# A change to a kernel

A Trainium2 kernel in raw Bass. Each change is traced through the code before it is run; then its result is given, and at the end why.

## The inputs

From the reference program:

~~~python
D_MODEL = 1024
BATCH = 1
SEQ = 1024
DEPTH = 1
D_MIX = D_MODEL
HEAD_DIM = 64
N_Q_HEADS = 8
N_KV_HEADS = 2
Q_PER_KV = N_Q_HEADS // N_KV_HEADS
D_ATTN = N_Q_HEADS * HEAD_DIM
D_CONV = D_MIX - D_ATTN
CONV_WIDTH = 31
WINDOW = 128
BLOCK = 128
N_BUCKETS = 32
MAX_EXACT = N_BUCKETS // 2
MAX_DISTANCE = 128
D_FF = int(math.ceil(8 * D_MODEL / 3 / 256) * 256)
EPS = 1e-6
D_Q = N_Q_HEADS * HEAD_DIM
D_KV = N_KV_HEADS * HEAD_DIM
D_IN = D_Q + 2 * D_KV + 2 * D_CONV
CHUNK = 64
Q_BLOCK = 128
MEM_LEN = 256
MLA_HEADS = 4
MLA_Q_RANK = 256
MLA_KV_RANK = 128
MLA_NOPE = 64
MLA_ROPE = 32
MLA_V = 128
ROPE_THETA = 10000.0
FOX_HEADS = 4
FOX_DIM = 64
CHK_HEADS = 4
CHK_DIM = 64
CHK_LEFT = 8
BAND = (CHK_LEFT + 1) * CHUNK
REL_MAX = 128
REL_SIZE = (CHUNK - 1) + REL_MAX + 1
A_WIDTH = MLA_HEADS * MLA_V
B_WIDTH = FOX_HEADS * FOX_DIM
C_WIDTH = CHK_HEADS * CHK_DIM
MIX_WIDTH = A_WIDTH + B_WIDTH + C_WIDTH
IN_WIDTH = sum(IN_SIZES)
CROSS_HEADS = 4
CROSS_DIM = 128
def setup_inputs(seed=0):
    out = dict(first_inputs(seed))
    for name, value in second_inputs(seed + 1).items():
        if name != "x":
            out[name + "_2"] = value
    return out
def setup_inputs(seed=0):
    import zlib
    import numpy as np
    out = dict(_drawn_inputs(seed))
    spreads = {}
    factors = {'attn_sinks': 8.0,
     'q_norm_2': 6.653,
     'norm_cross_2': 8.0,
     'norm_mem_2': 8.0,
     'norm_ffn_2': 2.757}
    for name, (base, spread) in spreads.items():
        noise = np.random.default_rng([zlib.crc32(name.encode()), seed]).standard_normal(out[name].shape)
        drawn = base * np.exp(spread * noise) if base else spread * noise
        out[name] = jnp.asarray(drawn.astype(out[name].dtype))
    for name, factor in factors.items():
        out[name] = (out[name] * factor).astype(out[name].dtype)
    return out
~~~

## The kernel

This version passes the check below. Parts that the changes do not touch are left out, as marked.

~~~python
import math
from contextlib import ExitStack
import numpy as np
import concourse.bass as bass
from concourse import mybir
F32 = mybir.dt.float32
F32R = mybir.dt.float32r
ACT = mybir.ActivationFunctionType
ALU = mybir.AluOpType
AX = mybir.AxisListType
S = 1024
D = 1024
NT = 8
# ... lines 14 to 19 left out
KB = 1024
# ... lines 21 to 41 left out
    def wait_ge(self, signal, key):
        if self.counting:
            return
        value = signal.at[key]
        if self.met.get(signal.sem.name, 0) < value:
            self.met[signal.sem.name] = value
            self.e.wait_ge(signal.sem, value)
    def ends(self, stage):
        self.stage_end[stage] = self.newest
# ... lines 51 to 80 left out
def weight_chunks(I, t2):
    plan, first = [], {}
# ... lines 83 to 113 left out
        first[name] = len(plan)
# ... lines 115 to 128 left out
    first["mem_k"] = len(plan)
    for m in range(4):
        cols(w_ckv, 128 * m)
    first["mem_v"] = len(plan)
# ... lines 133 to 146 left out
    first["narrow"] = len(plan)
    for i in range(0, 8, 2):
        rows(w_in2, [i, i + 1], [(0, 416), (1184, 1188)])
    first["fv"] = len(plan)
# ... lines 151 to 169 left out
    first["co"] = len(plan)
# ... lines 171 to 188 left out
def build(nc, ctx, I, out_dram):
    BASE = 16512
    off = {"stage": BASE, "wh": BASE + 8 * KB, "wl": BASE + (8 + 4 * RING) * KB}
    off["ah"] = off["wl"] + 4 * RING * KB
    off["al"] = off["ah"] + 32 * KB
    off["extra"] = SCRATCH + 128
    off["sg"] = off["al"] + 32 * KB
    off["big"] = off["sg"] + 4 * KB
    off["small"] = off["big"] + 88 * KB
    def sb(name, shape, at, dt=F32):
        return nc.alloc_sbuf_tensor_at(name, shape, dt, offset=at)
    def big(name, shape, kb, dt=F32):
        return sb(name, shape, off["big"] + int(kb * KB), dt)
    P = ctx.enter_context(nc.psum_tensor("P", [128, 8, 512], F32))
    PF = P[:, :, :].rearrange("p b n -> p (b n)")
    stage = [sb(f"stage{i}", [128, 1024], off["stage"] + 4 * KB * i) for i in range(2)]
    WH = [sb(f"wh{i}", [128, 1024], off["wh"] + 4 * KB * i, F32R) for i in range(RING)]
    WL = [sb(f"wl{i}", [128, 1024], off["wl"] + 4 * KB * i, F32R) for i in range(RING)]
    WS = [sb(f"ws{i}", [128, 1024], off["wl"] + 4 * KB * i) for i in range(RING)]
# ... lines 208 to 210 left out
    SG = [sb(f"sg{i}", [128, 512], off["sg"] + 2 * KB * i) for i in range(2)]
# ... lines 212 to 220 left out
    PE, AC, DV, PL = Port(), Port(), Port(), Port()
    SP = Port()
# ... lines 223 to 227 left out
    mm, tp, sc, pv = (signal(PE, "pe_" + n) for n in ("products", "transposes", "scores", "values"))
    wh, ah, cp, ex, sq, gl = (signal(AC, "act_" + n) for n in (
# ... lines 230 to 247 left out
    signals = [mm, tp, sc, pv, wh, ah, cp, ex, sq, gl, al, ev, xn, res, mx, sm, tap, zf, wd, wl, rs, ro, pz, ws, l_const,
# ... lines 249 to 265 left out
    plan, first = weight_chunks(I, t2_dram)
# ... lines 267 to 311 left out
        for before in ring_before[user]:
# ... lines 313 to 335 left out
        before = slot_before[n]
# ... lines 337 to 356 left out
    def send_to(c):
        e = AC.e
        while sent[0] < min(c + 1, len(plan)):
            n = sent[0]
            if in_sevens(n)[0] is None and in_downs(n)[0] is None:
                AC.wait_ge(l_stage[place(n)], n)
                ring_free(AC, (None, n))
                e.activation(WH[n % RING][:, 0:plan[n][0]], stage[place(n)][:, 0:plan[n][0]], ACT.Copy).then_inc(*wh.up(n))
            sent[0] += 1
    def low_half(port, n, sig):
        w = plan[n][0]
        port.wait_ge(wh, n)
        port.e.tensor_tensor(WL[n % RING][:, 0:w], stage[place(n)][:, 0:w], WH[n % RING][:, 0:w].bitcast(F32),
                             ALU.subtract).then_inc(*sig.up(n))
    def low_to(c):
        while lowered[0] < min(c + 1, len(plan)):
            n = lowered[0]
            if n not in lows_by_dve and in_sevens(n)[0] is None and in_downs(n)[0] is None:
                low_half(PL, n, wl)
            lowered[0] += 1
# ... lines 377 to 425 left out
    def columns_group(key, i, th, c, b, freed, rows, nk=8, last=1):
# ... lines 427 to 835 left out
    def mixer1_loads():
# ... lines 837 to 843 left out
        load_to(first["mem_k"] + 2)
# ... lines 845 to 951 left out
        mixed, first, second = [], list(first), list(second)
# ... lines 953 to 1181 left out
    def mixer1_pool():
        x_root(0)
        x_root(1)
        low_to(0)
        for t in range(2, 8):
            x_root(t)
        low_to(4)
# ... lines 1189 to 1196 left out
    MH = sb("mh", [128, 8, 256], off["ah"] + 16 * KB, F32R)
    ML = sb("ml", [128, 8, 256], off["al"] + 16 * KB, F32R)
    mem_sq = sb("mem_sq", [128, 1024], off["ah"] + 16 * KB)
    memx = [sb(f"memx{i}", [128, 1024], off["ah"] + (24 + 4 * i) * KB) for i in range(2)]
    gmem = sb("gmem", [128, 1024], off["al"] + 24 * KB)
    xk_out = sb("xk_out", [128, 4, 256], off["al"] + 28 * KB)
    xv_out = sb("xv_out", [128, 2, 512], off["ah"] + 24 * KB)
    yc1 = [big(f"yc1_{i}", [128, 512], 36 + 2 * i) for i in range(NT)]
    swa = [(n, g) for n in range(NT) for g in range(4)]
    N1 = len(swa)
    conv_at = (21, 22, 23, 24, 25, 26, 27, 28)
    TAPS_AT = {12: 2, 13: 3, 14: 4, **dict.fromkeys(range(15, 21), 5)}
    NORM_BY_DVE = 5
    def conv_step(i):
        return [tb for tb, at in enumerate(conv_at) if at == i]
    def swa_steps():
        for i in range(N1 + 3):
            if i >= 9 and i % 4 == 1:
                yield i, ("swa", i // 4 - 2)
            if 8 <= i <= 11:
                yield i, ("mem", (i - 8) // 2, i % 2)
            if 13 <= i <= 16:
                yield i, ("xk", i - 13)
            if i in (18, 20):
                yield i, ("xv", (i - 18) // 2)
            for tb in conv_step(i):
                yield i, ("yc", tb)
        yield N1 + 3, ("swa", 7)
# ... lines 1225 to 1231 stand in the diff
    def swa_rows(n):
        at = 128 + 48 * (n % 3)
        return [col(at + 8 * i, 8) for i in range(6)]
    def conv_cols(tb):
        at = 280 + 10 * (tb % 4)
        return col(at, 6), col(at + 6, 2), col(at + 8), col(at + 9), col(272 + tb)
    def mem_cols(i):
        return [col(320 + 3 * i + j) for j in range(3)]
    def mem_loads():
        e = SP.e
        after(SP, "q3")
        for i in range(2):
            e.dma_start(memx[i][:, :], I["mem_2"][0][128 * i:128 * i + 128, :]).then_inc(*l_mem.up(("x", i)))
        e.dma_start(gmem[:, :], I["norm_mem_2"][0].partition_broadcast(128)).then_inc(*l_mem.up("all"))
        load_to(first["out"] + 1)
        for t in range(2):
            SP.wait_ge(cp, ("xv", t))
        e.dma_start(kv_dram[0], xk_out[:, :, :].rearrange("p a b -> p (a b)")).then_inc(*l_kv.up("k"))
        e.dma_start(kv_dram[1], xv_out[:, :, :].rearrange("p a b -> p (a b)")).then_inc(*l_kv.up("all"))
    def swa_pe():
        e = PE.e
        def scores(i):
            n, g = swa[i]
            W, b = swa_width(i), i % 2
            claim(b, mx, ("swa", i))
# ... lines 1257 to 1263 left out
            ins.then_inc(*sc.up(("swa", i)))
        def turns(i):
# ... lines 1266 to 1268 left out
            PE.wait_ge(ex, ("swa", i))
# ... lines 1270 to 1273 left out
            ins.then_inc(*tp.up(("swa", i)))
        def values(i):
            n, g = swa[i]
# ... lines 1277 to 1288 left out
            ins.then_inc(*pv.up(("swa", i)))
# ... lines 1290 to 1310 left out
        def mem_key(m):
            c, b = first["mem_k"] + m, SWA_BANK["xk", m]
# ... lines 1313 to 1321 left out
        def mem_value(t):
            b = SWA_BANK["xv", t]
            claim(b, cp, ("xv", t))
            for i in range(8):
                c, ii = first["mem_v"] + i // 2, i % 2
# ... lines 1327 to 1330 left out
            for q in range(4):
                chunk_done[first["mem_v"] + q] = (mm, ("xv", 1))
        for i in range(N1 + 3):
            if i < N1:
                scores(i)
            if 2 <= i <= N1 + 1:
# ... lines 1337 to 1339 left out
            if i >= 9 and i % 4 == 1:
                o_turn(i // 4 - 2)
# ... lines 1342 to 1349 left out
            for c in Z_AT.get(i, ()):
                z_turn(0, c)
    def o1s(n):
        return SG[n % 2]
    def swa_on_dve(i):
        return (i % 2 == 0 and i > 22) or i in (4, 5, N1 - 1)
# ... lines 1356 to 1358 left out
    def swa_act():
        e = AC.e
        def turned(i):
            if not swa_on_dve(i):
                AC.wait_ge(tp, ("swa", i))
                if i >= 2:
                    AC.wait_ge(pv, ("swa", i - 2))
                out, in_ = swa_pt_view(i)
                e.activation(out, in_, ACT.Copy).then_inc(*cp.up(("swa_pt", i)))
        def exps(i):
            n, g = swa[i]
            W, s = swa_width(i), s1[i % 3]
            rsum, esum, nm, es = swa_rows(n)[0:4]
            AC.wait_ge(mx, ("swa", i))
# ... lines 1373 to 1375 left out
            ins.then_inc(*ex.up(("swa", i)))
# ... lines 1377 to 1379 left out
        for i in range(N1 + 3):
            if 2 <= i <= N1 + 1:
                turned(i - 2)
            if i < N1:
# ... lines 1384 to 1386 left out
            if i == N1 - 1:
# ... lines 1388 to 1420 left out
            if i >= N1:
                z_act(0, i - N1)
        z_act(0, 3)
        AC.ends("swa")
    def swa_dve():
        e = DV.e
        def turned(i):
            if swa_on_dve(i):
                DV.wait_ge(tp, ("swa", i))
                DV.wait_ge(pv, ("swa", i - 2))
                out, in_ = swa_pt_view(i)
                e.tensor_copy(out, in_).then_inc(*ev.up(("swa_pt", i)))
        def outputs(n):
            rsum, esum = swa_rows(n)[0:2]
            den, rden = swa_rows(n)[4:6]
            DV.wait_ge(ex, ("swa", 4 * n + 3))
# ... lines 1437 to 1441 left out
            DV.wait_ge(pv, ("swa", 4 * n + 3))
            if n >= 2:
                DV.wait_ge(tp, (("swa", n - 2), 0))
# ... lines 1445 to 1447 left out
        def maxima(i):
            n, g = swa[i]
            W, b, s = swa_width(i), i % 2, s1[i % 3]
            nm, es = swa_rows(n)[2:4]
            DV.wait_ge(sc, ("swa", i))
            DV.wait_ge(l_b1, "all")
            DV.wait_ge(sm, "nsink")
            if i >= 3:
                DV.wait_ge(tp, ("swa", i - 3))
            elif i < 2:
                DV.wait_ge(tp, ("v1", 1))
            for j in range(2):
                ins = e.tensor_tensor_reduce(out=s[:, j, 0:W], in0=P[:, b, 256 * j:256 * j + W],
                                             in1=b1[:, 2 * g + j, 256 - W:256], scale=1.0,
                                             scalar=nsink[:, 2 * g + j:2 * g + j + 1], op0=ALU.add, op1=ALU.min,
                                             accum_out=nm[:, 2 * g + j:2 * g + j + 1])
            ins.then_inc(*mx.up(("swa", i)))
            if g == 3:
                DV.wait_ge(mx, ("swa", i))
                e.tensor_tensor(es, nm, sinks[:, :], ALU.add).then_inc(*sm.up(("swa_es", n)))
        def conv_stat(tb):
            bs, mv = conv_cols(tb)[0:2]
            DV.wait_ge(cp, ("yc", tb))
            e.bn_stats(bs, yc1[tb][:, :]).then_inc(*sm.up(("bn", tb)))
            DV.wait_ge(sm, ("bn", tb))
            e.bn_aggr(mv, bs).then_inc(*sm.up(("mv", tb)))
        for i in range(N1 + 3):
            if i < N1:
# ... lines 1476 to 1481 stand in the diff
                e.tensor_tensor(ML[:, 4 * g:4 * g + 4, 128 * k:128 * k + 128],
# ... lines 1483 to 1489 stand in the diff
            for tb in conv_step(i - 1):
                conv_stat(tb)
            for tb in conv_step(i - 3):
                if tb >= NORM_BY_DVE:
                    DV.wait_ge(ro, ("yc", tb))
                    e.tensor_scalar(yc1[tb][:, :], yc1[tb][:, :], conv_cols(tb)[3], conv_cols(tb)[4], ALU.mult,
                                    ALU.add).then_inc(*ev.up(("yn", tb)))
            if i in (7, 8):
                k = i - 7
                DV.wait_ge(rs, ("mem", k))
                e.scalar_tensor_tensor(memx[k][:, :], memx[k][:, :], mem_cols(k)[2], gmem[:, :], ALU.mult,
                                       ALU.mult).then_inc(*xn.up(("mem", k)))
            some_taps(2 * len(taps) if i == max(TAPS_AT) else TAPS_AT.get(i, 0))
# ... lines 1503 to 1515 stand in the diff
            if i in (5, 6):
                s, v, r = mem_cols(i - 5)
                inverse_rms(s, epsc[:, 0:1], v, r, ("mem", i - 5), (sq, ("mem", i - 5)))
            if i in SEND_AT and i >= 20:
                low_to(SEND_AT[i])
            for tb in conv_step(i - 1):
                bs, mv, v, r, d = conv_cols(tb)
                inverse_rms(mv[:, 1:2], epsc[:, 0:1], v, r, ("yc", tb), (sm, ("mv", tb)))
                PL.wait_ge(rs, ("yc", tb))
                PL.e.tensor_tensor(v, mv[:, 0:1], r, ALU.mult).then_inc(*ro.up(("ym", tb)))
                PL.wait_ge(ro, ("ym", tb))
                PL.e.tensor_tensor(d, epsc[:, 1:2], v, ALU.subtract).then_inc(*ro.up(("yc", tb)))
        PL.ends("swa")
    ZH = big("zh", [128, 4, 1024], 0, F32R)
    ZL = big("zl", [128, 4, 1024], 16, F32R)
    ZS = [big(f"zs{c}", [128, 512], 68.5 + 2 * c) for c in range(4)]
    LN_BANKS = ((2, 0, 1, 3), (5, 6, 7, 0))
    Z_AT = {N1: (0,), N1 + 1: (1, 2), N1 + 2: (3,)}
    PW_BANKS = ((4, 1, 2, 3), (4, 5, 6, 7))
    def z_turn(th, c):
        b = LN_BANKS[th][c]
        claim(b, gl, ("z", th, c))
        for tb in range(4 * th, 4 * th + 4):
            PE.wait_ge(ev if tb >= NORM_BY_DVE else cp, ("yn", tb))
        for j in range(4):
            ins = PE.e.transpose(P[:, b, 128 * j:128 * j + 128], yc1[4 * th + j][:, 128 * c:128 * c + 128], ident[:, :])
        ins.then_inc(*tp.up(("z", th, c)))
    def z_act(th, c):
        cs = slice(512 * th, 512 * th + 512)
        AC.wait_ge(tp, ("z", th, c))
        if th:
            AC.wait_ge(al, ("z", 0, c))
        else:
            AC.wait_ge(mx, ("swa", N1 - 1))
        AC.e.activation(ZS[c][:, :], P[:, LN_BANKS[th][c], :], ACT.Silu, bias=cwt[:, c, 33:34],
                        scale=cwt[:, c, 32:33]).then_inc(*gl.up(("z", th, c)))
        if not z_on_dve(th, c):
# ... lines 1553 to 1559 stand in the diff
            DV.wait_ge(gl, ("z", th, c))
            DV.e.tensor_copy(ZH[:, c, cs], ZS[c][:, :]).then_inc(*ev.up(("z", th, c)))
            DV.wait_ge(ev, ("z", th, c))
        else:
            DV.wait_ge(ah, ("z", th, c))
        DV.e.tensor_tensor(ZL[:, c, cs], ZS[c][:, :], ZH[:, c, cs].bitcast(F32), ALU.subtract).then_inc(
            *al.up(("z", th, c)))
    def o_turn(n):
        transposes(o1s(n), 4, ("swa", n), (SWA_BANK["swa", n],), (ev, ("swa_o", n)))
    def o_act(n):
        transposed_hi(4, ("swa", n), (SWA_BANK["swa", n],), n, 0)
    def o_dve(n):
        transposed_lo(4, ("swa", n), (SWA_BANK["swa", n],), n, 0)
    def pw_pe():
        e = PE.e
        for th in range(2):
            for m in range(4):
                c, b = first["pw"] + m, PW_BANKS[th][m]
                claim(b, al, ("pw", th, m))
                PE.wait_ge(*lows(c))
                for k in range(4):
                    cs = slice(512 * th, 512 * th + 512)
                    PE.wait_ge(al, ("z", th, k))
                    ins = mm3(P[:, b, :], WH[c % RING][:, 128 * k:128 * k + 128], WL[c % RING][:, 128 * k:128 * k + 128],
                              ZH[:, k, cs], ZL[:, k, cs], k == 0, k == 3)
                ins.then_inc(*mm.up(("pw", th, m)))
# ... lines 1586 to 1595 stand in the diff
        return v.rearrange("p (u n two) -> p u two n", u=2, two=2)
    def conv_order(v):
        return v.rearrange("p (u two n) -> p u two n", u=2, two=2)
    def pw_act():
        e = AC.e
        for th in range(2):
            for m in range(4):
                AC.wait_ge(mm, ("pw", th, m))
                AC.wait_ge(l_kv, "all")
# ... lines 1605 to 1612 stand in the diff
        send_to(first["out"] + 1)
    def pw_dve():
        e = DV.e
        for th in range(2):
            for m in range(4):
                cs = slice(512 * th, 512 * th + 512)
                DV.wait_ge(ah, ("pw", th, m))
                e.tensor_tensor(token_order(AL[:, 4 + m, cs]), conv_order(P[:, PW_BANKS[th][m], :]),
                                token_order(AH[:, 4 + m, cs].bitcast(F32)), ALU.subtract).then_inc(*al.up(("pw", th, m)))
                if (th, m) == (0, 0):
                    o_dve(7)
                    for c in range(4):
                        z_dve(1, c)
        DV.ends("mixer1")
    def pw_pool():
        low_to(first["out"])
        PL.ends("mixer1")
        low_to(first["out"] + 1)
    def stored(port, name):
# ... lines 1632 to 1650 left out
    class DownPass(Pass):
# ... lines 1652 to 1655 left out
        def previous(self, t, n=4):
            i = ORDER.index(t) - n
            return ORDER[i] if i >= 0 else None
        def old_rows(self, t):
            i = ORDER.index(t) % 4
# ... lines 1661 to 1834 left out
    co_pass = LoadedPass("co", 1, h3, None, I["norm_ffn_2"][0], h4, co_began)
# ... lines 1836 to 1861 left out
    def rows_pool(ps, base, n, following):
        low_to(base + n - 1)
# ... lines 1864 to 1892 left out
    def out_ready(j, p, t):
        return [(al, (("swa", t), 0))] if p < 4 else [(al, ("pw", t // 4, p - 4))]
# ... lines 1895 to 1914 left out
    ES = {u: sb(f"es{i}", [128, 512], off["extra"] + 2 * KB * i) for i, u in enumerate(EARLY_SUMS)}
    ES[2, "S2"] = ES[0, "S2"]
    class Ffn:
# ... lines 1918 to 2062 left out
        def upper(self, u):
# ... lines 2064 to 2072 left out
            AC.e.activation(hi, src, ACT.Copy).then_inc(*wh.up((self.name, (m, op))))
# ... lines 2074 to 2203 left out
        def down_upper(self, u):
# ... lines 2205 to 2221 left out
            AC.e.activation(self.weight_place(u)[0], self.weight_whole(u), ACT.Copy).then_inc(
                *wh.up((self.name, "d", u)))
# ... lines 2224 to 2236 left out
        def lower_dve(self, m, op):
# ... lines 2238 to 2240 left out
            DV.wait_ge(wh, (self.name, (m, op)))
# ... lines 2242 to 2392 left out
        def down_lower(self, u):
# ... lines 2394 to 2399 left out
            DV.wait_ge(wh, (self.name, "d", u))
# ... lines 2401 to 2487 left out
        def lower(self, m, op):
# ... lines 2489 to 2491 left out
            PL.wait_ge(wh, (self.name, (m, op)))
# ... lines 2493 to 2576 left out
    class Heads:
# ... lines 2578 to 2600 left out
        def row_at(self, it, narrow, wide):
            for i in range(NT):
                if it == 4 * i + (wide if self.paired(4 * i) else narrow):
# ... lines 2604 to 2723 left out
        def act(self):
            e = AC.e
            self.began(AC)
            for it in range(self.steps()):
# ... lines 2728 to 2748 left out
                if it in self.sends:
                    send_to(self.sends[it])
# ... lines 2751 to 2828 left out
    fv = big("fv", [128, 8, 256], 8)
# ... lines 2830 to 2837 left out
    fk2 = [sb(f"fk2_{i}", [128, 1024], off["extra"] + 4 * KB * i, F32R) for i in range(3)] + [big("fk2_3", [128, 1024], 4, F32R)]
# ... lines 2839 to 2867 left out
    def chunk_sp():
# ... lines 2869 to 2881 left out
        load_to(first["fv"] + 2)
    def chunk_in_pe():
        for th in (1, 0):
# ... lines 2885 to 2958 left out
        for th in (1, 0):
# ... lines 2960 to 2963 left out
        DV.wait_ge(l_b2, "all")
        e.memset(b2[0:64, :, 576:640], -NEG)
        e.memset(b2[64:128, :, 0:64], -NEG).then_inc(*zf.up("b2"))
        DV.ends("chunk_in")
    def chunk_in_pool():
        low_to(first["chunk"] + 3)
        PL.ends("cq")
        low_to(first["chunk"] + 8)
        PL.ends("chunk_in")
    class Chunked(Heads):
        kind, dv, biased = "chunk", 64, True
        probs = [big(f"s2_{i}", [128, 640], 50 + 2.5 * i) for i in range(3)]
        paired_from = 12
        turned = [big(f"pt2_{i}", [128, 5, 128], 57.5 + 2.5 * i) for i in range(2)] + [
            sb("pt2_2", [128, 5, 128], off["extra"])]
        pairs_out = [sb(f"po2_{i}", [128, 128], off["extra"] + 3 * KB + 512 * i) for i in range(2)]
        def pt(self, x, g, w):
            return self.turned[x % 3][:, g:g + w, :]
        def ending_pe(self, it):
# ... lines 2983 to 2989 stand in the diff
            return cqs[:, h, 128 * i:128 * i + 128]
        def k(self, h, a, b):
            return [ck1[:, h, a:b], ck2[:, h, a:b]]
        def v(self, h, kb):
            return cv[:, kb, 64 * h:64 * h + 64]
        def inputs_ready(self, port, it):
            if it in (3, 7):
                port.wait_ge(cp, ("cv", CV_EARLY - 1 if it == 3 else NT - 1))
            if it:
                return
            for m in range(2):
                for th in range(2):
                    port.wait_ge(al, ("cq", m, th))
                    port.wait_ge(al, ("ck", m, th))
        def began(self, port):
            after(port, "chunk_in")
        def maximum(self, x):
            W, _, src = self.view(x)
            dst, bias = self.probs[x % 3][:, 0:W], b2[:, x % 4, 640 - W:640]
# ... lines 3009 to 3011 left out
            DV.wait_ge(zf, "b2")
            self.negated_maximum(x, src, dst, bias)
        def junk(self, i):
            return yc[:, i, :]
        def out_free(self, i):
            if i >= 1:
                DV.wait_ge(xn, ("chunk", i - 1))
        def later_pe(self, it):
            if CV_EARLY + it < NT:
                token_group("cv", first["cv"], 4, 256, cv_bank, cp, "ffn1", tiles=(CV_EARLY + it,))
        def filling_act(self, it):
            if CV_EARLY <= CV_EARLY + it - 1 < NT:
                cv_copy_act(CV_EARLY + it - 1)
        def later_act(self, it):
            pass
        def later_dve(self, it):
            i = self.row_at(it, 7, 10)
            if i is not None:
# ... lines 3030 to 3037 stand in the diff
    tt_ring = [big(f"tt_{i}", [128, 512], 56 + 2 * i) for i in range(2)]
    ropek = sb("ropek", [128, 8, 64], off["extra"] + 12 * KB)
    gq = sb("gq", [128, 384], off["extra"] + 4 * KB)
    fl = big("fl", [4, 1024], 0)
    ident_r = sb("ident_r", [128, 128], off["extra"] + 14 * KB, F32R)
    causal_r = sb("causal_r", [128, 128], off["extra"] + 14 * KB + 512, F32R)
    z1 = big("z1", [4, 1024], 56)
    def narrow_bank(t):
        return (2 * t - 1) % 8 if t else 0
    def narrow_turn_bank(t):
        return (2 * t + 2) % 8
    def narrow_cols(t):
        at = 378 + 6 * (t % 4)
# ... lines 3051 to 3061 stand in the diff
            ins = AC.e.activation(fqs[64 * s_:64 * s_ + 64, 2 * m + s_, 512 * th:512 * th + 512],
                                  P[64 * s_:64 * s_ + 64, fqk_bank("fq", m, th), :], ACT.Copy, scale=-0.125)
        ins.then_inc(*ah.up(("fq", m, th)))
    def fox_keys_act(m, th, s_):
        AC.wait_ge(mm, ("fk", m, th))
        for o_ in range(2):
            ins = AC.e.activation(fk1[64 * o_:64 * o_ + 64, 2 * m + s_, 512 * th:512 * th + 512],
                                  P[64 * s_:64 * s_ + 64, fqk_bank("fk", m, th), :], ACT.Copy)
        ins.then_inc(*ah.up(("fk", m, th, s_)))
    def fox_queries_dve(m, th):
        cs = slice(512 * th, 512 * th + 512)
        DV.wait_ge(ah, ("fq", m, th))
        for s_ in range(2):
            ins = DV.e.scalar_tensor_tensor(fqs[64 * (1 - s_):64 * (1 - s_) + 64, 2 * m + s_, cs],
                                            P[64 * s_:64 * s_ + 64, fqk_bank("fq", m, th), :], -0.125,
                                            fqs[64 * s_:64 * s_ + 64, 2 * m + s_, cs].bitcast(F32), ALU.mult, ALU.subtract)
        ins.then_inc(*al.up(("fq", m, th)))
    def fox_keys_dve(m, th, s_):
        cs = slice(512 * th, 512 * th + 512)
        DV.wait_ge(ah, ("fk", m, th, 1))
        for o_ in range(2):
            ins = DV.e.tensor_tensor(fk2[2 * m + s_][64 * o_:64 * o_ + 64, cs],
                                     P[64 * s_:64 * s_ + 64, fqk_bank("fk", m, th), :],
                                     fk1[64 * s_:64 * s_ + 64, 2 * m + s_, cs].bitcast(F32), ALU.subtract)
        ins.then_inc(*al.up(("fk", m, th, s_)))
    def fox_later_pe(j, ks):
        name, m = FOX_LATER[j]
        columns_part(name, m, 1, fqk_piece(name, m), fqk_bank(name, m, 1),
                     (al, (name, m, 1) if name == "fq" else (name, m, 1, 1)), rows_of("ffn1", 1), ks)
    def narrow_part_pe(ps):
        b = narrow_bank(0)
        if ps[0] == 0:
            claim(b, ev, ("nar", 0))
            wait_rows(PE, [(("ffn1", 0), 0), (("ffn1", 0), 4)])
        for p in ps:
            c, ii = first["narrow"] + p // 2, p % 2
            PE.wait_ge(*lows(c))
            cs = slice(420 * ii, 420 * ii + 420)
            ins = mm3(P[:, b, 0:420], AH[:, p, 0:128], AL[:, p, 0:128], WH[c % RING][:, cs], WL[c % RING][:, cs], p == 0,
                      p == 7)
        if ps[-1] == 7:
            ins.then_inc(*mm.up(("nar", 0)))
    def narrow_sp():
        e = SP.e
        after(SP, "chunk")
        load_to(first["fqk"] + 3)
        SP.wait_ge(sm, "cum")
        e.dma_start(f_dram, z1[:, :]).then_inc(*l_fb.up("rows"))
        load_to(first["uq"] + 1)
        SP.wait_ge(l_fb, "rows")
# ... lines 3112 to 3118 stand in the diff
    def narrow_pe():
        def turn(t):
            b = narrow_turn_bank(t)
            claim(b, al, ("nar", t))
            PE.wait_ge(ev, ("nar", t))
            PE.wait_ge(zf, "tt")
            for j in range(4):
                ins = PE.e.transpose(P[:, b, 128 * j:128 * j + 128], tt_ring[t % 2][:, 128 * j:128 * j + 128], ident[:, :])
            ins.then_inc(*tp.up(("nar", t)))
        def values(t, piece):
            b, c = fv_bank(t), first["fv"] + piece
            if piece == 0:
                claim(b, cp, ("fv", t))
            PE.wait_ge(*lows(c))
            for ii in range(4):
                p, cs = 4 * piece + ii, slice(256 * ii, 256 * ii + 256)
                ins = mm3(P[:, b, 0:256], AH[:, p, 128 * t:128 * t + 128], AL[:, p, 128 * t:128 * t + 128],
                          WH[c % RING][:, cs], WL[c % RING][:, cs], p == 0, p == 7)
            if piece:
                ins.then_inc(*mm.up(("fv", t)))
        def turns_behind(t):
            for u in {1: (), 2: (0, 1)}.get(t, (t - 1,)):
                turn(u)
        token_group("nar", first["narrow"], 2, 420, narrow_bank, ev, "ffn1", turns_behind, range(1, NT))
        for t in range(4):
            values(t, 0)
        turn(NT - 1)
        PE.ends("narrow")
        for t in range(4):
            values(t, 1)
        for t in range(4, NT):
            values(t, 0)
# ... lines 3151 to 3157 stand in the diff
        fox_later_pe(0, range(8))
    def narrow_act():
        e = AC.e
        after(AC, "chunk")
        def turned(t):
            b, cs = narrow_turn_bank(t), slice(128 * t, 128 * t + 128)
            AC.wait_ge(tp, ("nar", t))
            e.activation(CH[:, :, cs], P[:, b, 0:384].rearrange("p (k c) -> p k c", k=3), ACT.Copy).then_inc(
                *ah.up(("nar", t)))
            e.activation(kpe[64:96, cs], P[64:96, b, 384:512], ACT.Copy)
            e.activation(fl[0:4, cs], P[0:4, b, 384:512], ACT.Copy).then_inc(*cp.up(("nar", t)))
        for t in range(NT):
            b, T, s = narrow_bank(t), tt_ring[t % 2], narrow_cols(t)[0]
            AC.wait_ge(mm, ("nar", t))
            if t >= 2:
                AC.wait_ge(tp, ("nar", t - 2))
            e.activation(T[:, 0:256], P[:, b, 0:256], ACT.Square, accum_out=s[:, 0:1])
            e.activation(T[:, 256:384], P[:, b, 256:384], ACT.Square, accum_out=s[:, 1:2]).then_inc(*sq.up(("nar", t)))
            if t:
                turned(t - 1)
        send_to(first["fv"] + 1)
        turned(NT - 1)
        AC.ends("narrow")
# ... lines 3181 to 3188 left out
        for t in range(NT):
            AC.wait_ge(mm, ("fv", t))
            e.activation(fv[:, t, :], P[:, fv_bank(t), 0:256], ACT.Copy).then_inc(*cp.up(("fv", t)))
# ... lines 3192 to 3195 left out
        for m in range(2):
            for s_ in range(2):
                fox_keys_act(m, 0, s_)
        AC.ends("fqk")
        fox_queries_act(0, 1)
    def narrow_dve():
# ... lines 3202 to 3236 left out
        DV.ends("narrow")
        after(DV, "narrow")
# ... lines 3239 to 3245 left out
        DV.wait_ge(zf, "z1")
        e.tensor_tensor_scan(z1[:, :], z1[:, :], fl[:, :], 0.0, ALU.mult, ALU.add).then_inc(*sm.up("cum"))
        for m in range(2):
            fox_queries_dve(m, 0)
        for m in range(2):
            for s_ in range(2):
                fox_keys_dve(m, 0, s_)
        DV.ends("fqk")
        fox_queries_dve(0, 1)
    def narrow_pool():
        for t in range(NT):
            _, v, r = narrow_cols(t)
            inverse_root(v, r, ("nar", t), (sm, ("nar_v", t)))
        PL.ends("narrow")
        low_to(first["uq"])
        PL.ends("fqk")
    CHUNK_TURNS = (0, 3, 7, 11, 15, 19, 23, 25)
    class Fox(Heads):
        kind, dv, biased, paired_from = "fox", 64, True, 16
        probs = [sb(f"p3_{i}", [128, 1024], off["ah"] + 4 * KB * i) for i in range(3)]
        turned = [[sb(f"pt3_0{i}", [128, 4, 128], off["ah"] + 12 * KB + 2 * KB * i) for i in range(2)],
                  [sb("pt3_10", [128, 4, 128], off["extra"] + 12 * KB), sb("pt3_11", [128, 4, 128], off["wl"] + 12 * KB)],
                  [sb(f"pt3_2{g}", [128, 4, 128], off["wh"] + (12 + 2 * g) * KB) for g in range(2)]]
        pairs_out = [big(f"po3_{i}", [128, 128], 86.5 + i / 2) for i in range(2)]
        outs = 2 * [big(f"o3_{i}", [128, 256], 58 + i) for i in range(2)] + 2 * [
            sb(f"o3_{2 + i}", [128, 256], off["wh"] + (16 + i) * KB) for i in range(2)]
        squares = 2 * [big(f"sq3_{i}", [128, 256], 60 + i) for i in range(2)] + 2 * [
            sb(f"sq3_{2 + i}", [128, 256], off["wh"] + (18 + i) * KB) for i in range(2)]
        sends = {1: first["uq"] + 1}
        gain = (512, 768)
        k0 = 4
        def pt(self, x, g, w):
            return self.turned[x % len(self.turned)][g // 4][:, g % 4:g % 4 + w, :]
        def width(self, i):
            return 0, 128 * i + 128
        def q(self, h, i):
            return fqs[:, h, 128 * i:128 * i + 128]
        def k(self, h, a, b):
            return [fk1[:, h, a:b], fk2[h][:, a:b]]
        def v(self, h, kb):
            return fv[:, kb, 64 * h:64 * h + 64]
        def inputs_ready(self, port, it):
            if it in (0, 16):
                for m in range(2):
                    port.wait_ge(al, ("fq", m, it // 16))
                    port.wait_ge(al, ("fk", m, it // 16, 1))
            if it == 0:
                port.wait_ge(cp, "causal")
                port.wait_ge(cp, ("fv", NT - 1))
        def mask_on_pe(self, x):
            return self.kind == "fox"
        def began(self, port):
            after(port, "fqk")
        def maximum(self, x):
            W, _, src = self.view(x)
            DV.wait_ge(l_nar, "all")
            DV.wait_ge(sc, (self.kind, x))
            DV.wait_ge(l_fb, (1 if W > 512 else 0, 3))
            self.negated_maximum(x, src, self.probs[x % 3][:, 0:W], fb[:, x % 4, 0:W])
        def before_last_turn(self):
            for h in (1, 2):
                mla_keys_pe(h, 0)
        def ending_pe(self, it):
            if it in (self.n, self.n + 2, self.n + 3, self.n + 4):
                mla_queries_pe((self.n, self.n + 2, self.n + 3, self.n + 4).index(it), 0)
# ... lines 3311 to 3318 stand in the diff
                mla_copy_act("mk", it - self.n - 6, 0)
        def ending_dve(self, it):
            if it in (self.n + 1, self.n + 2):
                for h in range(2):
                    mla_key_rope_dve(2 * (it - self.n - 1) + h, 0)
# ... lines 3324 to 3339 stand in the diff
            if self.row_at(it, 9, 11) is not None:
                return self, self.row_at(it, 9, 11)
            if self.kind == "fox" and it in CHUNK_TURNS:
                return chunked, CHUNK_TURNS.index(it)
            return None, 0
        def turns_by_dve(self, x, g):
            return x >= 16 and (x + g // 4) % 2
        def turn_args(self, who, i, it):
            n = who.nh * who.dv // 128
            return n, (who.kind, i), (6 if self.paired(it) else 6 + i % 2,)
        def later_pe(self, it):
            self.filling_pe(it)
            who, i = self.turn_key(it)
            if who:
                n, key, banks = self.turn_args(who, i, it)
                src = yc[:, i, :] if who is chunked else self.outs[i % len(self.outs)]
                transposes(src, n, key, banks, (xn, (who.kind, i)))
        def later_act(self, it):
            who, i = self.turn_key(it)
# ... lines 3359 to 3371 left out
        def pool(self):
            low_to(first["uq"] + 1)
# ... lines 3374 to 3445 left out
    def mla_rope_dve(h, th):
        e = DV.e
        n = ROPES.index((h, th))
# ... lines 3449 to 3462 left out
    def mla_rope_pool(h, th):
        o = mq[64:96, h, 512 * th:512 * th + 512]
        PL.wait_ge(ev, ("mq", h, th))
        PL.e.tensor_tensor(o, o, rtmp[ROPES.index((h, th)) % 2][64:96, :], ALU.add).then_inc(*ro.up((h, th)))
# ... lines 3467 to 3471 left out
    class Latent(Fox):
# ... lines 3473 to 3475 left out
        probs = [sb(f"p4_{i}", [128, 1024], off["extra"] + 4 * KB * i) for i in range(3)]
        turned = [[big(f"pt4_{i}{g}", [128, 4, 128], (24, 32)[g] + 2 * i) for g in range(2)] for i in range(2)]
        outs = [sb("o4_0", [128, 512], off["extra"] + 12 * KB), sb("o4_1", [128, 512], off["sg"] + 2 * KB)]
        squares = [sb("sq4_0", [128, 512], off["al"] + 2 * KB), big("sq4_1", [128, 512], 52)]
        sends = {14: first["wo"], 17: first["wo"] + 1, 19: first["wo"] + 2, 21: first["wo"] + 3, 23: first["wo"] + 4}
# ... lines 3481 to 3512 left out
        def filling_dve(self, it):
            if it in (1, 5, 9, 13):
                mla_rope_dve(it // 4, 1)
            if it in (2, 3, 6, 7):
                mla_key_rope_dve((2, 3, 6, 7).index(it), 1)
        def junk(self, i):
            return self.squares[i // 4][:, :]
        def pool(self):
# ... lines 3521 to 3531 left out
            for i, c in ((2, first["wo"] + 1), (3, first["wo"] + 3), (4, first["wo"] + 4)):
                self.roots(i)
                PL.wait_ge(xn, (self.kind, i))
                low_to(c)
# ... lines 3536 to 3550 left out
    def xq_sp():
# ... lines 3552 to 3557 left out
        load_to(first["co"] + 3)
# ... lines 3559 to 3563 left out
        for m, th in XQ_ORDER:
# ... lines 3565 to 3585 left out
        queries(1, 1)
        send_to(c + 5)
        queries(2, 1)
        queries(3, 0)
        queries(3, 1)
        AC.ends("xq")
    def xq_dve():
        for turn in wo_pass.last_turns:
            wo_pass.turn_dve(*turn)
        DV.ends("xq")
    def xq_pool():
        low_to(first["co"] + 1)
        PL.ends("xq")
    class Cross(Fox):
        kind, dv, biased, paired_from = "cross", 128, False, None
        ending_pe, ending_act, ending_dve = Heads.ending_pe, Heads.ending_act, Heads.ending_dve
        pairs = ((0,), (1,), (2,), (3,))
        pt, maximum, turns_by_dve, before_last_turn = Heads.pt, Heads.maximum, Heads.turns_by_dve, Heads.before_last_turn
        filling_act, mask_on_pe = Heads.filling_act, Heads.mask_on_pe
# ... lines 3605 to 3611 stand in the diff
            return xq[:, h, 128 * i:128 * i + 128]
        def k(self, h, a, b):
            return [xk[:, h, a:b]]
        def v(self, h, kb):
            return xv[:, kb, 128 * h:128 * h + 128]
        def inputs_ready(self, port, it):
            if it % 16 < 4:
                port.wait_ge(cp, ("xq", it % 4, it // 16))
            if it == 0:
                port.wait_ge(l_xkv, "all")
        def began(self, port):
            after(port, "xq")
            stored(port, "wo")
        def square(self, i):
            pass
        def mask(self, x, W, src):
            pass
        def turn_key(self, it):
            if it == self.steps() + 2:
# ... lines 3631 to 3646 left out
        def pool(self):
            low_to(first["co"] + 3)
            PL.ends("cross")
    cross = Cross()
    def tensor_program():
# ... lines 3652 to 3667 left out
        rows_pe(co_pass, first["co"], FOUR, in_order, co_ready, cross.last_turn_pe)
        PE.ends("co")
        ffn2.pe()
    def scalar_program():
# ... lines 3672 to 3685 left out
        rows_act(co_pass, first["co"], 4, ffn2.first_units_act)
# ... lines 3687 to 3704 left out
    def pool_program():
# ... lines 3706 to 3716 left out
        rows_pool(wo_pass, first["wo"], 8, lambda: low_to(first["xq"] + 1))
        xq_pool()
        cross.pool()
        rows_pool(co_pass, first["co"], 4, ffn2.first_units_pool)
        ffn2.pool()
    def sync_program():
# ... lines 3723 to 3736 left out
        for name in ("out", "ffn1", "wo", "co"):
# ... lines 3738 to 3795 left out
~~~

## The check

Each version is built for the chip and then run in the instruction-level simulator with its race detector on. The run must end, and the outputs must be finite and agree with the reference within bounds. A version can fail by a data race, a semaphore race, a deadlock, NaN or inf, wrong values, a read of memory that it has not written, or a refusal by the build. The simulator fills memory that was never written with NaN and refuses most reads of bytes that still belong to an earlier tile.

## Change 1, to the kernel above

~~~diff
--- before.py
+++ after.py
@@ -1225,7 +1225,7 @@
     SWA_BANK = {key: (7, 2)[x % 2] for x, (_, key) in enumerate(swa_steps())}
     SEND_AT = {7: first["mem_k"] + 3, 12: first["mem_v"], 14: first["mem_v"] + 1, 15: first["mem_v"] + 2,
                17: first["mem_v"] + 3, 20: first["pw"], 22: first["pw"] + 1, 24: first["pw"] + 2, 26: first["pw"] + 3}
-    LOW_AT = {6: first["mem_k"] + 2, 9: first["mem_k"] + 3, 13: first["mem_v"], 15: first["mem_v"] + 1,
+    LOW_AT = {3: first["mem_k"] + 2, 9: first["mem_k"] + 3, 13: first["mem_v"], 15: first["mem_v"] + 1,
               16: first["mem_v"] + 2, 18: first["mem_v"] + 3}
     def swa_width(i):
         return 128 if swa[i][0] == 0 else 256
@@ -1476,6 +1476,8 @@
                 maxima(i)
             if i in LOW_AT and i > 15:
                 low_by_dve_to(LOW_AT[i])
+            if i == 10:
+                o_dve(0)
             if 9 <= i <= 12:
                 k, g = (i - 9) // 2, (i - 9) % 2
                 DV.wait_ge(ah, ("mem", k, g))
@@ -1483,7 +1485,7 @@
                                 P[:, SWA_BANK["mem", k, g], :].rearrange("p (k c) -> p k c", k=4),
                                 MH[:, 4 * g:4 * g + 4, 128 * k:128 * k + 128].bitcast(F32),
                                 ALU.subtract).then_inc(*al.up(("mem", k, g)))
-            if i >= 10 and i % 4 == 2:
+            if i > 10 and i % 4 == 2:
                 o_dve(i // 4 - 2)
             if 2 <= i <= N1 + 1:
                 turned(i - 2)
@@ -1503,13 +1505,14 @@
             if i == N1 + 2:
                 z_dve(0, 1)
                 z_dve(0, 2)
+            if i == N1 + 2:
+                z_dve(0, 3)
             if i >= 3 and swa[i - 3][1] == 3:
                 outputs(swa[i - 3][0])
             if i in LOW_AT and i <= 15:
                 low_by_dve_to(LOW_AT[i])
             if i == N1 + 1:
                 z_dve(0, 0)
-        z_dve(0, 3)
         DV.ends("swa")
     def swa_pool():
         for i in range(N1 + 3):
@@ -1553,7 +1556,7 @@
             AC.wait_ge(gl, ("z", th, c))
             AC.e.activation(ZH[:, c, cs], ZS[c][:, :], ACT.Copy).then_inc(*ah.up(("z", th, c)))
     def z_on_dve(th, c):
-        return th == 0 and c != 1
+        return th == 0 and c in (0, 2)
     def z_dve(th, c):
         cs = slice(512 * th, 512 * th + 512)
         if z_on_dve(th, c):
@@ -1586,10 +1589,10 @@
                 if th == 1:
                     chunk_done[c] = (mm, ("pw", 1, m))
                 if (th, m) == (0, 0):
-                    z_turn(1, 0)
-                    o_turn(7)
-                    PE.ends("swa")
-                    for k in range(1, 4):
+                    for k in range(4):
+                        if k == 2:
+                            o_turn(7)
+                            PE.ends("swa")
                         z_turn(1, k)
         PE.ends("mixer1")
     def token_order(v):
@@ -1605,8 +1608,9 @@
                 e.activation(token_order(AH[:, 4 + m, 512 * th:512 * th + 512]), conv_order(P[:, PW_BANKS[th][m], :]),
                              ACT.Copy).then_inc(*ah.up(("pw", th, m)))
                 if (th, m) == (0, 0):
+                    z_act(1, 0)
                     o_act(7)
-                    for c in range(4):
+                    for c in range(1, 4):
                         z_act(1, c)
                     send_to(first["out"])
         AC.ends("mixer1")
@@ -2983,7 +2987,7 @@
             if self.n <= it < self.n + 4:
                 narrow_part_pe(range(2 * (it - self.n), 2 * (it - self.n) + 2))
         outs = [big("o2", [128, 256], 86.5)]
-        sends = {3: first["narrow"] + 3, 6: first["fv"]}
+        sends = {11: first["narrow"] + 3, 15: first["fv"]}
         def width(self, i):
             return max(0, 128 * i - 512), 128 * i + 128
         def q(self, h, i):
@@ -3030,8 +3034,8 @@
                 self.scaled(i, yc[:, i, :], gout[:, 768:1024])
         def pool(self):
             for i in range(NT):
-                if i < 2:
-                    low_to(self.sends[3 + 3 * i])
+                if i in (2, 3):
+                    low_to(self.sends[4 * i + 3])
                 self.roots(i)
             PL.ends(self.kind)
     chunked = Chunked()
@@ -3051,11 +3055,12 @@
         return col(at, 2), col(at + 2, 2), col(at + 4, 2)
     def fv_bank(t):
         return (1 + t) % 8
-    FOX_LATER = (("fq", 0), ("fq", 1), ("fk", 0), ("fk", 1))
+    FOX_FIRST = (("fq", 0), ("fq", 1), ("fk", 0), ("fk", 1))
+    FOX_LATER = (("fq", 0), ("fk", 0), ("fk", 1), ("fq", 1))
     def fqk_piece(name, m):
         return first["fqk"] + (2 if name == "fk" else 0) + m
     def fqk_bank(name, m, th):
-        return 1 + 2 * m if th else (4 if name == "fq" else 6) + m
+        return 1 + 2 * (FOX_LATER.index((name, m)) % 2) if th else (4 if name == "fq" else 6) + m
     def fox_queries_act(m, th):
         AC.wait_ge(mm, ("fq", m, th))
         for s_ in range(2):
@@ -3112,7 +3117,7 @@
         for th in range(2):
             if th:
                 load_to(first["wo"] + 1)
-            SP.wait_ge(mm, ("fk", 1, th))
+            SP.wait_ge(mm, ("fq" if th else "fk", 1, th))
             for h in range(4):
                 e.dma_start(fb[:, h, 512 * th:512 * th + 512],
                             f_dram[h, 512 * th:512 * th + 512].partition_broadcast(128)).then_inc(*l_fb.up((th, h)))
@@ -3151,7 +3156,7 @@
             values(t, 1)
         for c in range(2):
             chunk_done[first["fv"] + c] = (mm, ("fv", NT - 1))
-        for name, m in FOX_LATER:
+        for name, m in FOX_FIRST:
             columns_group(name, m, 0, fqk_piece(name, m), fqk_bank(name, m, 0),
                           (al, (name, m, 0) if name == "fq" else (name, m, 0, 1)), rows_of("ffn1", 0))
         PE.ends("fqk")
@@ -3311,8 +3316,8 @@
             if it == self.n + 5:
                 mla_keys_pe(0, 0)
         def ending_act(self, it):
-            if it in (6, 7, 9, 10):
-                fox_keys_act(it // 3 - 2, 1, it % 3)
+            if it in (4, 5, 8, 9):
+                fox_keys_act(it // 4 - 1, 1, it % 2)
             if self.n + 2 <= it <= self.n + 5:
                 mla_copy_act("mq", it - self.n - 2, 0)
             if it in (self.n + 6, self.n + 7):
@@ -3324,16 +3329,16 @@
             if it in (self.n + 4, self.n + 6, self.n + 7):
                 mla_rope_dve((self.n + 4, self.n + 6, self.n + 7).index(it), 0)
         def filling_pe(self, it):
-            if it < 9:
-                fox_later_pe(1 + it // 3, range(3 * (it % 3), min(8, 3 * (it % 3) + 3)))
+            if it < 12:
+                fox_later_pe(1 + it // 4, range(2 * (it % 4), 2 * (it % 4) + 2))
         def filling_act(self, it):
-            if it == 3:
+            if it == 12:
                 fox_queries_act(1, 1)
         def filling_dve(self, it):
-            if it == 3:
+            if it in (6, 7, 10, 11):
+                fox_keys_dve(it // 4 - 1, 1, it % 2)
+            if it == 13:
                 fox_queries_dve(1, 1)
-            if it in (8, 9, 11, 12):
-                fox_keys_dve((it - 2) // 3 - 2, 1, (it - 2) % 3)
         def junk(self, i):
             return self.squares[i][:, :]
         def turn_key(self, it):
@@ -3605,7 +3610,7 @@
         probs = [big(f"p5_{i}", [128, 256], i) for i in range(3)]
         turned = [big(f"pt5_{i}", [128, 2, 128], 3 + i) for i in range(2)]
         outs = [big(f"o5_{i}", [128, 512], 6 + 2 * i) for i in range(2)]
-        sends = {3: first["co"] + 2, 6: first["co"] + 3}
+        sends = {6: first["co"] + 2, 10: first["co"] + 3}
         def width(self, i):
             return 0, 256
         def q(self, h, i):
~~~

### Trace

1. Hunks in order.
 - `LOW_AT`: chunk mem_k+2 is lowered by DVE at i=3 instead of 6.
 - `swa_dve`: `o_dve(0)` moves ahead of the mem subtraction at i=10. `z_dve(0, 3)` moves from after the loop to i=34, ahead of `outputs(7)`.
 - `z_on_dve`: the upper half of (0,3) goes from DVE to ACT (ZH, signals ev and ah).
 - `pw_pe`: `z_turn(1, 0)`, `z_turn(1, 1)`, `o_turn(7)`, then 2 and 3. `pw_act`: `z_act(1, 0)` before `o_act(7)`.
 - Chunked `sends` {3,6} becomes {11,15}, and the Pool lowers at rows 2 and 3.
 - Fox: `FOX_LATER` is now fq0, fk0, fk1, fq1. Banks alternate 1/3 by that index, and the PE, ACT, DVE and SP places move.
 - Cross `sends`: {3,6} becomes {6,10}.

2. LOW_AT. `SEND_AT` starts at 7 with mem_k+3, and the old lowering of mem_k+2 at i=6 preceded that. The send of mem_k+2 therefore comes before the first SEND_AT step. `send_to` is on ACT and does not await a DVE step between 3 and 6 in the printed lines. The slot's release lies in omitted lines. No fault is shown.

3. `o_dve(0)` at i=10. SWA_BANK alternates: mem(0,0) 7, swa0 2, mem(0,1) 7, mem(1,0) 2. `o_dve(0)` needs `o_turn(0)` at i=9, which needs `outputs(0)`. That runs on DVE at i=6, since `swa[3][1] == 3`. It is earlier in DVE order, so there is no cycle. The `i > 10` test gives rows 1..6 at 14..34, each once.

4. `z_dve(0, 3)` before `outputs(7)`. Does its producer need `outputs(7)`? It waits `ah ("z",0,3)`, from `z_act(0, 3)` after the ACT loop, from `z_turn(0, 3)` at PE i=34 in bank 3. The omitted bank of the values matters. `LN_BANKS[1]` places z(1,0) and z(1,1) in 5 and 6, scores hold 0/1 and SWA_BANK 7/2. Bank 3 is thus most likely a turn bank, which DVE `turned(30)` empties at i=32. The chain then closes without `outputs(7)`.
 ZH c=3 (big 12..14 KB) is now written by ACT. The write follows `tp ("z",0,3)`, issued after the last SWA matmuls. The Trainium skill states that matmuls complete in program order, so PE readers are done. `AC.wait_ge(mx, ("swa", N1 - 1))` covers DVE up to the last maximum.
 ev for ("z",0,3) loses its increment and its only wait together.

5. Pointwise reorder. Counting 26 SWA_BANK keys gives swa7 index 25, bank 2. The PE uses 5, 6, 2, 7, 0. Bank 6 depends at most on `outputs(7)`, already behind DVE when it reaches `pw_dve`. ACT needs `tp ("z",1,0)` first, then swa7, matching PE order. DVE does `o_dve(7)` and then z(1,0..3); waiting for the later ah value also covers z(1,0), since the skill calls ScalarE strict FIFO. The stage end on PE still has swa7 as newest signal. No cycle.

6. Chunked sends. The Pool expression `4 * i + 3` gives 11 and 15 for i=2, 3, both keys of `sends`. Does ACT reach 11 without `roots(2)`? DVE scales row 2 no earlier than it=8+7=15, and the Pool runs `roots(2)` before waiting for the send of 15. `narrow_part_pe` reads narrow+3 only from it=n+3. `low_to(first["chunk"] + 8)` covers chunks before narrow+3: cq/ck four and cv two make narrow = chunk+6, so cv is not delayed. This closes.

7. Fox banks. th=1: fq0 bank 1, fk0 bank 3, fk1 bank 1, fq1 bank 3. PE: fk0 at it 0..3, fk1 4..7, fq1 8..11, two k steps each, all eight. ACT keys at 4,5 give m=0, s=0,1; at 8,9 m=1. DVE 6,7 and 10,11 match. fq1 claims bank 3 after `al ("fk",0,1,1)` of DVE it=7. fq1 is copied at ACT 12 and DVE 13, before the it=16 input wait. The SP wait on fq1 is now the last product. The banks and signals close.

8. Fox weights. fq1 is now read at it 8..11 instead of 0..2. Where are its bytes? `fqk_piece("fq", 1)` = fqk+1, in `WH[c % RING]`. Fox also places `pt3_2{g}` at `off["wh"] + (12 + 2 * g) * KB`, slot 3, and o3/sq3 for rows 4..7 at wh+16..20, slot 4.
 RING is omitted. wh+20 KB inside WH asks for at least five, and 16.125+8+8*RING+64+4+88 KB below 224 KB allows at most five. So RING=5.
 Fox holds uq and uq+1 for `mla_queries_pe` and `mla_keys_pe` at it n onward while slots 3 and 4 carry pt3/o3, so uq=fqk+4 and uq+1 are in slots 0..2. Hence fqk is in slot 1 or 2.

9. Which one? With fqk in slot 1, fk0 would be in slot 3, and the passing code read it through it=5. `pt3_2` first serves x=2, whose turn copy falls at about it=4 if Heads lags by two as `swa_act` does. That would put the copy of x=2 into the slot while fk0 is still being read, which makes slot 1 less likely.
 With fqk in slot 2, fq1 is in slot 3 and was finished at it=2, just before x=2. A plan count agrees: 14 input chunks (1792/128), 4+4 memory, 4 pointwise, 8 out, 44+47 for ffn1, 12 to fqk gives 137, and 137 % 5 = 2. The count uses omitted lines, so it is strong inference rather than proof.

10. Follow slot 3 in the changed order. ACT copies the turned probabilities of x=2 into `pt3_20` at about it=4 (one block, columns 0..127), x=5 at about 7 (two blocks), x=8 at about 10 (three). PE reads WH slot 3 columns 0..255 at it=8 and 256..511 at it=9 as the weights of fq1. Columns 0..255 now hold probabilities, so the upper half of the second query projection for tokens 512..1023 is wrong while its WL half is intact.

11. Would this surface as a race? x=5's copy is awaited by PE for its values near it=8. x=8's copy follows its turn, issued after the it=8 and 9 reads, and covers k=0..2 only, while it=10 reads k=4,5. These are mostly ordered accesses to finite data. Were the copy guarded by the ring's release it would hang, but no printed line guards `pt` so.

12. Cross sends: chunks co+2 and co+3 are needed only in `rows_pe(co_pass, ...)`. The Pool's `low_to(first["co"] + 3)` waits and nothing printed in Cross needs it earlier. This closes.

13. Weighing: the SWA, chunk and Cross moves close on printed lines or are only left open by omitted ones. The Fox reorder keeps fq1's weights live past the first use of `pt3_2` in the same bytes. The forecast is finite but wrong queries, with a hang or a race as less likely forms.

Verdict before the run: it gives wrong values (chance of passing: 32 in 100).

### Result

The version read memory that it had not written, or went out of bounds.

~~~text
RuntimeError: Attempt to read data for sbuf tensor wh3_54 (id: 11) accessed memory that's potentially conflicting with
  - pt3_20_249 (line 199, 
~~~

## Trying a fix

Step 10 found this fault: the refused read of wh3_54 (id 11) is the second query projection's weight read, and pt3_20_249 is the turned tile written over it. Line 199 belongs to that tile's entry; the message is cut there. The projection must again finish at step 2.

~~~diff
--- before.py
+++ after.py
@@ -3057,5 +3057,5 @@
         return (1 + t) % 8
     FOX_FIRST = (("fq", 0), ("fq", 1), ("fk", 0), ("fk", 1))
-    FOX_LATER = (("fq", 0), ("fk", 0), ("fk", 1), ("fq", 1))
+    FOX_LATER = (("fq", 0), ("fq", 1), ("fk", 0), ("fk", 1))
     def fqk_piece(name, m):
         return first["fqk"] + (2 if name == "fk" else 0) + m
@@ -3118,5 +3118,5 @@
             if th:
                 load_to(first["wo"] + 1)
-            SP.wait_ge(mm, ("fq" if th else "fk", 1, th))
+            SP.wait_ge(mm, ("fk", 1, th))
             for h in range(4):
                 e.dma_start(fb[:, h, 512 * th:512 * th + 512],
@@ -3317,6 +3317,6 @@
                 mla_keys_pe(0, 0)
         def ending_act(self, it):
-            if it in (4, 5, 8, 9):
-                fox_keys_act(it // 4 - 1, 1, it % 2)
+            if it in (7, 8, 11, 12):
+                fox_keys_act((it - 7) // 4, 1, (it - 7) % 4)
             if self.n + 2 <= it <= self.n + 5:
                 mla_copy_act("mq", it - self.n - 2, 0)
@@ -3330,14 +3330,16 @@
                 mla_rope_dve((self.n + 4, self.n + 6, self.n + 7).index(it), 0)
         def filling_pe(self, it):
-            if it < 12:
-                fox_later_pe(1 + it // 4, range(2 * (it % 4), 2 * (it % 4) + 2))
+            if it < 3:
+                fox_later_pe(1, range(3 * it, min(8, 3 * it + 3)))
+            elif it < 11:
+                fox_later_pe(2 + (it - 3) // 4, range(2 * ((it - 3) % 4), 2 * ((it - 3) % 4) + 2))
         def filling_act(self, it):
-            if it == 12:
+            if it == 3:
                 fox_queries_act(1, 1)
         def filling_dve(self, it):
-            if it in (6, 7, 10, 11):
-                fox_keys_dve(it // 4 - 1, 1, it % 2)
-            if it == 13:
+            if it == 3:
                 fox_queries_dve(1, 1)
+            if it in (9, 10, 13, 14):
+                fox_keys_dve((it - 9) // 4, 1, (it - 9) % 4)
         def junk(self, i):
             return self.squares[i][:, :]
~~~

The products of fq1 end at step 2, as in the passing kernel, before pt3_20 is first written. The keys keep two products a step, at 3 to 6 and 7 to 10, and their last DVE piece is at 14, before step 16 needs it. Banks 1 and 3 still alternate. The risks are a left-out use of bank 3 near step 14, and a hidden fault in another moved part. Chance of passing: 77 in 100.

The patched version passed the check.

The pass confirms that the moved Fox lines no longer read a slot another tile has taken; the patched version was not run on a chip. It cures the fault without added order, but gives up the late `("fq", 1)`: order, banks and the SP wait are as before the change, and of the Fox part only the two-product key steps, with their later copies, remain. The forecast's "before pt3_20 is first written" rests on the turn lag in left-out lines. The try's "must again finish at step 2" is stricter than the need: with `pt3_20` left at this place, each weight read has to come before `pt3_20` is first written on the bytes that it reads, and step 2 is the place that the passing kernel used. No hunk was tested alone.

## Why change 1 failed

The rule comes from the stated check: most reads of bytes that belong to another tile are refused, this weight read among them, and a wait that only orders the read behind the other tile's write does not help. Before the change the early place of `("fq", 1)` protected these lines: its last weight read came before the first turned tile of x=2. That version passed the race detector, so the order must be held. By the code and the inferred lag a chip would be harmed too: PE would take probabilities as query weights. The values on a chip are not run.

The trace in hindsight. Steps 8 to 10 reached the true pair. The false step is 13: "The forecast is finite but wrong queries". It builds on step 11, whose "These are mostly ordered accesses to finite data" may be true but does not decide the result. The forecast assumed that the simulator lets the read through and judges only the output, although the check as printed says it "refuses most reads of bytes that still belong to an earlier tile". Step 11's ordering argument is useful for excluding a race.

The recount holds: 16.125+8+40+64+4+88 = 220.125 KB for RING=5, and 228.125 KB for six, above 224. The plan count 14+8+4+8+91+12 = 137 leaves remainder 2, which puts fqk+1 in slot 3, and the message agrees. The 32 percent chance was too generous for a fault traced this closely. The patched version passed with the SWA, chunk and Cross moves in place, so none of them hid a second fault that this check finds.

To carry over. When a reorder delays the last read of a ring slot, compare it with the first write of every tensor laid by hand on that slot. If the read comes after such a write to the bytes that it reads, and the slot has not been written anew between, this simulator refuses most such reads, a matmul's weight read among them, even when the accesses are ordered and the data finite; if it is ordered before the first write, the shared bytes do that read no harm.
